# A change to a kernel

A Trainium2 kernel in raw Bass. Each change is traced through the code before it is run; then its result is given, and at the end why.

## The inputs

From the reference program:

~~~python
D_MODEL = 1024
BATCH = 1
SEQ = 256
DEPTH = 2
N_MIXERS = 2
N_ATTN_LAYERS = (DEPTH + 1) // 2
N_HGRN_LAYERS = DEPTH // 2
ATT_HEADS = 16
ATT_HEAD_DIM = 64
ATT_KV_HEADS = 2
Q_LORA_RANK = 256
IDX_HEADS = 8
IDX_DIM = 128
INDEX_TOPK = 256
Q_BLOCK = 128
ATT_KV_DIM = ATT_KV_HEADS * ATT_HEAD_DIM
ATT_IN_DIM = Q_LORA_RANK + 2 * ATT_KV_DIM + IDX_DIM + IDX_HEADS
HGRN_EXPAND = 128
HGRN_HEADS = D_MODEL // HGRN_EXPAND
HGRN_F_DIM = HGRN_HEADS * HGRN_EXPAND
HGRN_V_DIM = D_MODEL // HGRN_HEADS
HGRN_CHUNK = 64
HGRN_IN_DIM = 2 * HGRN_F_DIM + D_MODEL + D_MODEL
D_FF = -(-8 * D_MODEL // (3 * 256)) * 256
ROPE_THETA = 500000.0
ATT_ROT_DIM = ATT_HEAD_DIM // 4
IDX_ROT_DIM = IDX_DIM // 4
DEEPNORM_ALPHA = (2 * DEPTH) ** 0.25
DEEPNORM_BETA = (8 * DEPTH) ** -0.25
LN_EPS = 1e-5
RMS_EPS = 1e-6
DEPTH_2 = 1
N_HEADS = 16
HEAD_DIM = D_MODEL // N_HEADS
D_FF_2 = ((8 * D_MODEL // 3 + 255) // 256) * 256
CONV_WIDTH = 3
MOBA_BLOCK = 256
MOBA_TOPK = 3
MOBA_QCHUNK = 32
def setup_inputs(seed=0):
    out = dict(first_inputs(seed))
    for name, value in second_inputs(seed + 1).items():
        if name != "x":
            out[name + "_2"] = value
    return out
def setup_inputs(seed=0):
    import zlib
    import numpy as np
    out = dict(_drawn_inputs(seed))
    spreads = {}
    factors = {'att_g_cq': 8.0,
     'att_g_ik': 8.0,
     'att_b_ik': 8.0,
     'hgrn_lb_logits': 4.135,
     'hgrn_g_norm': 8.0,
     'attn_norm_2': 7.371,
     'ffn_norm_2': 3.898,
     'conv_b_2': 3.909,
     'final_norm_2': 2.871}
    for name, (base, spread) in spreads.items():
        noise = np.random.default_rng([zlib.crc32(name.encode()), seed]).standard_normal(out[name].shape)
        drawn = base * np.exp(spread * noise) if base else spread * noise
        out[name] = __import__('jax').numpy.asarray(drawn.astype(out[name].dtype))
    for name, factor in factors.items():
        out[name] = (out[name] * factor).astype(out[name].dtype)
    return out
~~~

## The kernel

This version passes the check below. Parts that the changes do not touch are left out, as marked.

~~~python
from contextlib import ExitStack
import numpy as np
import concourse.bass as bass
from concourse import mybir
F32 = mybir.dt.float32
F32R = mybir.dt.float32r
I32 = mybir.dt.int32
U8 = mybir.dt.uint8
ALU = mybir.AluOpType
ACT = mybir.ActivationFunctionType
AXX = mybir.AxisListType.X
P = 128
T = 256
RT = T // P
D = 1024
KT = D // P
HALF = D // 2
# ... lines 18 to 32 left out
HH, DH = 8, 128
CHUNK = 64
PAIRS = 8
OUT_AFTER = (2, 4, 6, 7)
LEVELS = 7
MASKED = 4
# ... lines 39 to 58 left out
def weight_units(w):
# ... lines 60 to 62 left out
    def down(m, tiles):
        v = m.rearrange("(t p) n -> p t n", p=P)
        return [[(0, 2, D, v[:, 2 * j:2 * j + 2, :])] for j in range(tiles // 2)]
    w_in = w["att_w_in"]
    a = up(w_in, 0)
# ... lines 68 to 74 stand in the diff
    for c in (0, 2, 4, 1, 3, 5):
        m += up(w["w_qkv_2"], 512 * c)
    m += down(w["w_o_2"], 8)
    return a, h, m
N_A, N_H, N_M, N_F = 9, 20, 16, 3 * NFF
U_IN, U_IQ, U_UQ, U_AO = 0, 3, 4, 5
U_F0 = N_A
U_H = U_F0 + N_F
U_HO = U_H + 16
U_F1 = U_H + N_H
U_M = U_F1 + N_F
# ... lines 86 to 88 left out
class Chain:
    def __init__(self, eng, sem):
        self.eng, self.sem, self.n = eng, sem, 0
# ... lines 92 to 95 left out
    def __call__(self, ins):
        self.eng.wait_ge(self.sem, self.mark(ins))
def build(nc, w, out):
    ctx = ExitStack()
    with ctx:
        def sb(name, shape, dt=F32):
            return ctx.enter_context(nc.sbuf_tensor(name, shape, dt))
        sems = {}
        def S(name):
            if name not in sems:
                sems[name] = ctx.enter_context(nc.semaphore(name))
            return sems[name]
# ... lines 108 to 112 left out
        h = sb("h", [P, RT, D])
# ... lines 114 to 117 left out
        gvec = sb("gvec", [P, D])
# ... lines 119 to 125 left out
        work = sb("work", [P, 24500])
# ... lines 127 to 129 left out
        def flat(ap):
            return ap.rearrange("p a b -> p (a b)")
# ... lines 132 to 142 left out
        PG = ctx.enter_context(nc.psum_tensor("PG", [P, 2, 512], F32))
        PA = ctx.enter_context(nc.psum_tensor("PA", [P, 4, 512], F32))
        TB = ctx.enter_context(nc.psum_tensor("TB", [P, 2, 512], F32))
# ... lines 146 to 192 left out
        vi = carve(RT, D)
        sg = carve(RT, D)
        fT = carve(HH, T)
        kTh = carve(HH, T)
        qTh = carve(HH, T)
        qd = carve(HH, T)
        decay = [fT]
# ... lines 200 to 203 left out
        oh = qh
        sqh = flat(qd).rearrange("p (a b) -> p a b", a=RT)
        ssq = carve(16)
        gno = carve(DH)
# ... lines 208 to 229 left out
        ev = {}
        n = 0
        turned_p, turned_o = {"": [], "2": []}, {"": [], "2": []}
        for name, k in (("x", 4), ("c0", 2), ("cq", 1), ("ki", 2), ("qi", 4), ("q", 4), ("heads", ""),
                        ("n1", 4), ("f0", 2 * NFF), ("n2", 4), ("hf", 4), ("hk", 4), ("hq", 4), ("ho", 4), ("n3", 4),
                        ("f1", 2 * NFF), ("y1", 4), ("q2a", 2), ("k2a", 2), ("heads", "2"),
                        ("y2", 4), ("f2", 2 * NFF)):
            if name == "heads":
                for p in range(PAIRS):
                    turned_p[k] += [n, n + 1]
                    n += 2
                    if p == 2 and k:
                        ev["q2b"], ev["k2b"] = n, n + 2
# ... lines 243 to 247 left out
            ev[name] = n
            n += k
        def bc(row, n_):
            return bass.AP(row.tensor, row.offset, [[0, n_]] + [list(x) for x in row.ap])
# ... lines 252 to 261 left out
        def freed(eng, e):
            eng.wait_ge(bank_free(e), e // 2 + 1)
        def quarter(q):
            return slice(q * UNIT // 4, (q + 1) * UNIT // 4)
        def rope(eng, link, x, heads, half, c0):
            n_ = heads * half
            cos = trig[:, :, 0, c0:c0 + half].unsqueeze(2).broadcast_to([P, RT, heads, half])
            sin = trig[:, :, 1, c0:c0 + half].unsqueeze(2).broadcast_to([P, RT, heads, half])
            x1, x2 = x[:, :, :, 0:half], x[:, :, :, half:2 * half]
            r = [t[:, :, 0:n_].rearrange("p r (g c) -> p r g c", g=heads) for t in (rt1, rt2, rt3, rt4)]
            eng.tensor_tensor(r[0], x1, cos, ALU.mult)
            eng.tensor_tensor(r[1], x2, sin, ALU.mult)
            eng.tensor_tensor(r[2], x2, cos, ALU.mult)
# ... lines 275 to 285 stand in the diff
                if u >= RING:
                    sp.wait_ge(S("w_used"), u - RING + 1)
            def load(u):
                slot_free(u)
                for o, t, c, view in units[u]:
# ... lines 291 to 297 left out
            def load_down(slot, i, down):
                dst = raw[:, slot, :].rearrange("p (t c) -> p t c", t=2)
                v = down.rearrange("(g t p) n -> p g t n", p=P, t=2)[:, bass.ds(i, 1), :, :]
                sp.dma_start(dst, v.rearrange("p g t n -> p (g t) n")).then_inc(S(f"w_loaded{slot}"), 16)
            def ffn(U, gate, val, down):
# ... lines 303 to 305 left out
                for i in range(1, NFF):
# ... lines 307 to 312 left out
                    load_down(u % RING, i - 1, down)
                slot_free(U + N_F - 1)
                load_down((U + N_F - 1) % RING, NFF - 1, down)
            hv = w["x"].rearrange("(r p) n -> p r n", p=P)
            sp.dma_start(h[:, 0, :], hv[:, 0, :]).then_inc(S("x_loaded0"), 16)
            for u in range(2):
                _, tiles, cols, view = units[u][0]
                for g, landed_ in enumerate((f"first_loaded{u}", f"w_loaded{u}")):
                    dst = raw[:, u, g * UNIT // 2:(g + 1) * UNIT // 2].rearrange("p (t c) -> p t c", c=cols)
# ... lines 322 to 328 left out
            ffn(U_F1, *w["ffn1"])
# ... lines 330 to 338 left out
        def _(pool):
# ... lines 340 to 381 left out
            pool.dma_start(rel_dram, relv[0:HQ, :].unsqueeze(1).broadcast_to([HQ, P, REL_W]))\
# ... lines 383 to 389 left out
            for f in range(2):
                pool.wait_ge(S("q_a"), f + 1)
                q_half = qr[:, :, f * HALF:(f + 1) * HALF].rearrange("p r (g c) -> p r g c", g=HQ // 2)
# ... lines 393 to 409 left out
            pool.dma_start(gno, bc(w["hgrn_g_norm"], P)).then_inc(S("lb_loaded"), 16)
# ... lines 411 to 413 left out
            hf = flat(qd)[:, 0:P]
            for n_ in range(MASKED):
                m = 1 << n_
# ... lines 417 to 419 left out
                v3 = hf.rearrange("p (b q) -> p b q", q=2 * m)
                link(pool.affine_select(out=v3, in_=v3, compare_op=ALU.is_ge, fill=0.0, base=0,
                                        pattern=[[-2 * m, nb], [0, 2 * m]], channel_multiplier=1))
                link(pool.affine_select(out=v3, in_=v3, compare_op=ALU.is_ge, fill=0.0, base=m - 1,
                                        pattern=[[2 * m, nb], [0, 2 * m]], channel_multiplier=-1))
# ... lines 425 to 432 stand in the diff
                power(C_LN[2][r])
            load_gb(3)
            pool.dma_start(gatt, bc(w["attn_norm_2"], P)).then_inc(S("gatt"), 16)
            for k in C_YLN + C_YRMS:
                power(k)
# ... lines 438 to 446 left out
            def gate_value(i):
                freed(pool, ev["f2"] + 2 * i + 1)
# ... lines 449 to 456 left out
        for u in range(U_ALL + RING):
            two = any(U <= u < U + N_F and (u - U < 2 or ((u - U) % 3 != 1 and u != U + N_F - 1))
                      for U in (U_F0, U_F1, U_F2))
# ... lines 460 to 463 left out
        def hi(u):
            if u >= U_ALL:
                return
            s, g = u % RING, u % HRING
            nc.scalar.wait_ge(S(f"w_loaded{s}"), landed[u])
            if u >= HRING:
                nc.scalar.wait_ge(S("w_used"), u - HRING + 1)
            n_ = unit_len(u)
            nc.scalar.activation(whi[:, g, 0:n_], raw[:, s, 0:n_], ACT.Copy).then_inc(S("w_hi"), 1)
        def lo(u):
            if u >= U_ALL:
                return
            s, g = u % RING, u % HRING
            n_ = unit_len(u)
            nc.vector.wait_ge(S("w_hi"), u + 1)
            nc.vector.tensor_tensor(wlo[:, s, 0:n_], raw[:, s, 0:n_], whi[:, g, 0:n_].bitcast(F32),
                                    ALU.subtract).then_inc(S("w_lo"), 1)
        def hi_quarter(u, q):
# ... lines 482 to 485 left out
            ins = nc.scalar.activation(whi[:, g, quarter(q)], raw[:, s, quarter(q)], ACT.Copy)
# ... lines 487 to 495 left out
        @block.scalar
        def _(act):
            ac = nc.scalar
            link = Chain(act, S("act_chain"))
            def turned(e):
# ... lines 501 to 508 stand in the diff
                      .then_inc(S("x_hi"), 1)
            def x_hi_rows(name, r):
                for g in range(2):
                    e = ev[name] + 2 * r + g
                    turned(e)
                    ac.activation(xhi[:, 4 * g:4 * g + 4, r * P:(r + 1) * P],
                                  TB[:, e % 2, :].rearrange("p (k c) -> p k c", k=4), ACT.Copy)\
                      .then_inc(S("x_hi"), 1)
            squared = [0]
            def row_squares(r, ready):
                for f in range(2):
# ... lines 520 to 523 left out
                    ac.activation(squares[:, f, :], h[:, r, f * HALF:(f + 1) * HALF], ACT.Square,
                                  accum_out=ve[:, 8 + 2 * r + f:9 + 2 * r + f]).then_inc(S("h_sq"), 1)
            def copy_turned(name, dst, tiles=range(0, KT, 2)):
                for j, k in enumerate(tiles):
                    e = ev[name] + (k // 2 if name in ("hf", "hk") else j)
                    turned(e)
                    ac.activation(flat(dst[:, k:k + 2, :]), TB[:, e % 2, :], ACT.Copy)\
                      .then_inc(bank_free(e), 1)
            def out_hi(tag, g):
                e = turned_o[tag][g]
                turned(e)
                ac.activation(flat(xhi[:, 2 * g:2 * g + 2, :]), TB[:, e % 2, :], ACT.Copy).then_inc(S("x_hi"), 1)
            def attention(tag, probs_made):
                def probs(hd):
                    act.wait_ge(S("amin" + tag), 2 * hd + 2)
                    for r, (a, b) in enumerate(((0, 128), (128, 384))):
                        ac.activation(pr[:, hd % 4, a:b], pr[:, hd % 4, a:b], ACT.Exp, scale=-1.0,
# ... lines 541 to 544 left out
                for p in range(PAIRS):
# ... lines 546 to 550 left out
                    ac.activation(pT[:, hd % 4, :], TB[:, e % 2, 0:384], ACT.Copy).then_inc(S("odd_turned" + tag), 1)
# ... lines 552 to 554 left out
            def ffn(k, U, name):
                T0 = ev[name]
                def f_hi(i):
                    for f in range(2):
                        act.wait_ge(S("t_full"), i * 2 + (T0 + f + 1))
                        ac.activation(fhi[:, f, :], TB[:, (T0 + f) % 2, 0:T], ACT.Copy).then_inc(S("x_hi"), 1)
                def gates(i, u):
# ... lines 562 to 565 left out
                    ac.activation(fe, sums[:, 0:2, 0:FC], ACT.Sigmoid).then_inc(S("gate"), 1)
                def gate_row(r):
                    ac.activation(fe[:, r, :], PG[:, r, 0:FC], ACT.Sigmoid).then_inc(S("gate" if r else "gate_rows"), 1)
                def f_hi_row(r):
                    e = T0 + 2 * (NFF - 1) + r
                    turned(e)
                    ac.activation(xhi[:, 0:2, r * P:(r + 1) * P], TB[:, e % 2, 0:T].rearrange("p (f c) -> p f c", f=2),
                                  ACT.Copy).then_inc(S("x_hi"), 1)
# ... lines 574 to 599 left out
            for u in range(2):
                act.wait_ge(S(f"first_loaded{u}"), 16)
                ac.activation(whi[:, u, first], raw[:, u, first], ACT.Copy).then_inc(S("first_hi"), 1)
                act.wait_ge(S(f"w_loaded{u}"), landed[u])
                ac.activation(whi[:, u, second], raw[:, u, second], ACT.Copy).then_inc(S("w_hi"), 1)
# ... lines 605 to 610 left out
            ac.activation(pin[:, :, 0:512], PG[:, :, :], ACT.Copy).then_inc(S("pin"), 1)
# ... lines 612 to 618 left out
            ac.activation(flat(xhi[:, 0:2, :]), TB[:, ev["cq"] % 2, :], ACT.Copy).then_inc(S("x_hi"), 1)
            hi(5)
            full(U_IQ)
            ac.activation(qi[:, 0, :], flat(PA[:, 0:2, :]), ACT.Copy).then_inc(S("qi_a"), 1)
            e = ev["ki"]
            turned(e)
            ac.activation(flat(kT), TB[:, e % 2, :], ACT.Copy).then_inc(bank_free(e), 1)
            turned(e + 1)
            ac.activation(kiT, TB[:, (e + 1) % 2, 0:T], ACT.Copy).then_inc(bank_free(e + 1), 1)
            copy_turned("qi", qiT)
            hi(6)
            for hd in range(HI):
# ... lines 631 to 633 left out
                ac.activation(relu[:, hd % 2, :], PA[:, hd % 4, 0:384], ACT.Relu).then_inc(S("relu"), 1)
# ... lines 635 to 663 left out
            ac.activation(lb, lb1, ACT.Sigmoid, scale=-1.0).then_inc(S("lb_sig"), 1)
            def gate(dst, j, ps, what):
                ac.activation(dst[:, :, j * HALF:(j + 1) * HALF], ps, ACT.Sigmoid).then_inc(S(what), 1)
            hi(U_H + 3)
            full(U_H + 1)
            gate(kr, 0, PG[:, :, :], "f_sig")
# ... lines 670 to 672 left out
            gate(kr, 1, PA[:, 0:2, :], "f_sig")
# ... lines 674 to 676 left out
            gate(qh, 0, PA[:, 2:4, :], "q_sig")
            hi(U_H + 8)
            copy_turned("hf", fT, (0, 2))
            hi(U_H + 9)
            full(U_H + 7)
            gate(qh, 1, PG[:, :, :], "q_sig")
            copy_turned("hf", fT, (4, 6))
            hi(U_H + 10)
            copy_turned("hk", kTh, (0, 2))
            hi(U_H + 11)
            copy_turned("hk", kTh, (4, 6))
            full(U_H + 9)
            ac.activation(vi[:, :, 0:HALF], PA[:, 0:2, :], ACT.Copy).then_inc(S("vi"), 1)
            hi(U_H + 12)
            copy_turned("hq", qTh)
            hi(U_H + 13)
            def take(i):
                m = 1 << i
                for b in range(4):
                    act.wait_ge(S("lv_full"), 4 * i + b + 1)
                    for o in range(0, P, 2 * m):
                        src = PA[o:o + m, b, 0:4 * CHUNK].rearrange("p (g c) -> p g c", g=4)[:, :, o // 2:o // 2 + m]
                        last = ac.activation(aT[o:o + m, 0:2, 2 * b:2 * b + 2, o + m:o + 2 * m]
                                             , src.rearrange("p (r c) m -> p r c m", r=2), ACT.Copy)
# ... lines 701 to 726 stand in the diff
            x_hi_rows("n3", 1)
            ffn(1, U_F1, "f1")
            hi(U_M + 2)
            normed = lambda r, f: act.wait_ge(S("norm"), 4 * 3 + 2 * r + f + 1)
            row_squares(0, normed)
# ... lines 732 to 735 left out
            def qkv_rows(c):
                full(U_M + 2 * c + 1)
                for r in range(RT):
                    dst = dsts[c % 3][:, r, (c // 3) * HALF:(c // 3 + 1) * HALF]
                    scale = rstd[:, r:r + 1] if c % 3 else ve[:, 4 + r:5 + r]
                    last = ac.activation(dst, PA[:, 2 * (c % 2) + r, :], ACT.Copy, scale=scale)
# ... lines 742 to 796 left out
            def conv_first(i):
# ... lines 798 to 800 left out
                for s in range(2):
                    act.wait_ge(S("t_full"), i * 2 + (T0 + s + 1))
                    for f in range(2):
                        ac.activation(cv[:, 2 * s + f, :], TB[:, (T0 + s) % 2, f * T:(f + 1) * T], ACT.Identity,
                                      scale=cwi[:, 2, s, f:f + 1], bias=cwi[:, 3, s, f:f + 1])\
                          .then_inc(S("conv0"), 1)
            def conv_gate(i):
                freed(act, T0 + 2 * i + 1)
                ac.activation(ce, cv[:, 0:2, :], ACT.Sigmoid).then_inc(S("cgate"), 1)
            def conv_hi(i):
# ... lines 811 to 814 left out
                ac.activation(dst[:, 0:2, :], fhT, ACT.Copy).then_inc(S("c_hi"), 1)
# ... lines 816 to 836 left out
        def _(vec):
# ... lines 838 to 841 left out
            def full(u):
                vec.wait_ge(S("w_used"), u + 1)
            nxhi = [0]
            def lo_of_bank(dst, e, src_hi):
                nxhi[0] += 1
# ... lines 847 to 854 stand in the diff
                    nxhi[0] += 1
                    vec.wait_ge(S("x_hi"), nxhi[0])
                    parts = (z[:, 4 * g:4 * g + 4, r * P:(r + 1) * P] for z in (xlo, xhi))
                    dst, src_hi = parts
                    e = ev[name] + 2 * r + g
                    bank = TB[:, e % 2, :].rearrange("p (k c) -> p k c", k=4)
                    ve_.tensor_tensor(dst, bank, src_hi.bitcast(F32), ALU.subtract).then_inc(bank_free(e), 1)
            def out_lo(tag, g):
                lo_of_bank(flat(xlo[:, 2 * g:2 * g + 2, :]), turned_o[tag][g], flat(xhi[:, 2 * g:2 * g + 2, :]))
            def attention(tag, bias, first_minima):
                def minima(hd):
                    vec.wait_ge(S("logit" + tag), hd // 2 + 1)
                    for r, (a, b) in enumerate(((0, 128), (128, 384))):
                        ve_.tensor_tensor_reduce(pr[:, hd % 4, a:b], PG[:, hd % 2, a:b], bias(hd, r), 1.0, 3e38,
                                                 ALU.add, ALU.min, amin[:, hd, r:r + 1])\
                           .then_inc(S("amin" + tag), 1)
                def turn_out(hd):
                    e = turned_p[tag][hd]
                    turned(e)
                    ve_.tensor_copy(pT[:, hd % 4, :], TB[:, e % 2, 0:384]).then_inc(S("even_turned" + tag), 1)
                def reciprocals(p):
                    heads = slice(2 * p, 2 * p + 2)
                    vec.wait_ge(S("prob" + tag), 4 * p + 4)
                    return link.mark(ve_.reciprocal(arec[:, heads, :], asum[:, heads, :]))
                def output(hd):
                    e = turned_p[tag][hd]
                    vec.wait_ge(S("pv" + tag), hd + 1)
                    ve_.tensor_tensor(orow[:, :, HD * hd:HD * hd + HD],
                                      TB[:, e % 2, 384:512].rearrange("p (r c) -> p r c", r=RT),
                                      arec[:, hd, :].unsqueeze(2).broadcast_to([P, RT, HD]), ALU.mult)\
# ... lines 885 to 980 left out
            def ffn(k, U, name):
                T0 = ev[name]
                x0 = nxhi[0]
                def f_lo(i):
                    for f in range(2):
                        vec.wait_ge(S("x_hi"), i * 2 + (x0 + f + 1))
# ... lines 987 to 1001 left out
                def f_lo_row(r):
                    e = T0 + 2 * (NFF - 1) + r
                    rows = slice(r * P, (r + 1) * P)
                    vec.wait_ge(S("x_hi"), x0 + 2 * NFF - 1 + r)
# ... lines 1006 to 1058 left out
            ve_.tensor_copy(relT[0:BUCKETS, :], TB[0:BUCKETS, e % 2, 0:HQ]).then_inc(bank_free(e), 1)
# ... lines 1060 to 1073 left out
            ve_.tensor_scalar(relv[0:HQ, 0:T], PA[0:HQ, 2, 0:T], -1.0, None, ALU.mult).then_inc(S("relv"), 1)
# ... lines 1075 to 1101 left out
            ve_.tensor_copy(qi[:, 1, :], flat(PA[:, 2:4, :])).then_inc(S("qi_b"), 1)
# ... lines 1103 to 1120 left out
            n_ = 0
            for k in range(TOPK // 8):
                src = score if k == 0 else left
                for find in (True, False):
                    for r, (a, b) in enumerate(((0, 128), (128, 384))):
                        if n_ >= 2:
                            vec.wait_ge(S("topk"), n_ - 1)
# ... lines 1128 to 1132 left out
                        n_ += 1
            vec.wait_ge(S("topk"), n_)
# ... lines 1135 to 1139 left out
            lo(U_F0 + 1)
            add_and_layer_norm(U_AO + 3, 0, "n1")
            lo(U_F0 + 2)
            second_rows = ffn(0, U_F0, "f0")
            add_and_layer_norm(U_F0 + N_F - 1, 1, "n2", second_rows)
            lo(U_H + 2)
            vec.wait_ge(S("lb_sig"), 1)
            link(ve_.tensor_scalar(lb1, lb, -1.0, 1.0, ALU.mult, ALU.add))
            def forget(j):
                cols = slice(j * HALF, (j + 1) * HALF)
                v = kr[:, :, cols]
                lbb = lb[:, cols].unsqueeze(1).broadcast_to([P, RT, HALF])
                lb1b = lb1[:, cols].unsqueeze(1).broadcast_to([P, RT, HALF])
                vec.wait_ge(S("f_sig"), j + 1)
                link(ve_.tensor_tensor(v, v, lb1b, ALU.mult))
                link(ve_.tensor_tensor(lf[:, :, cols], v, lbb, ALU.add))
                ve_.tensor_scalar(v, lf[:, :, cols], -1.0, 1.0, ALU.mult, ALU.add).then_inc(S("kr"), 1)
            def silu(j, ps):
                v = qh[:, :, j * HALF:(j + 1) * HALF]
                vec.wait_ge(S("q_sig"), j + 1)
                ve_.tensor_tensor(v, v, ps, ALU.mult).then_inc(S("qh"), 1)
            lo(U_H + 3)
            forget(0)
            lo(U_H + 4)
            lo(U_H + 5)
            forget(1)
            lo(U_H + 6)
            lo(U_H + 7)
            silu(0, PA[:, 2:4, :])
            lo(U_H + 8)
            lo(U_H + 9)
# ... lines 1171 to 1186 stand in the diff
            def take(i):
                n_ = P if i == MASKED else P // 2
                for b in range(4):
                    if i == MASKED:
                        vec.wait_ge(S("diag_full"), b + 1)
                    else:
                        vec.wait_ge(S("lv_full"), 4 * i + b + 1)
                    for r in range(RT):
                        dst = aT[:, r, 2 * b:2 * b + 2, :]
                        src = PA[:, b, r * 2 * n_:(r + 1) * 2 * n_].rearrange("p (h c) -> p h c", h=2)
                        mk = maskt[:, i, :]
                        if i < MASKED:
                            m = 1 << i
                            dst = dst.rearrange("p h (b s m) -> p h b s m", s=2, m=m)[:, :, :, 1, :]
                            src = src.rearrange("p h (b m) -> p h b m", m=m)
                            mk = mk.rearrange("p (b s m) -> p b s m", s=2, m=m)[:, :, 1, :]
                        for c in range(2):
                            ins = ve_.copy_predicated(dst[:, c], mk, src[:, c])
                    ins.then_inc(S("lv_taken"), 1)
# ... lines 1206 to 1212 stand in the diff
            decayed(0)
            take(0)
            for i in range(2, 7):
                whole(i)
            lo(U_H + 14)
            decayed(1)
            take(1)
            lo(U_H + 15)
            decayed(2)
            take(2)
            lo(U_H + 16)
            decayed(3)
# ... lines 1225 to 1262 stand in the diff
            second_rows = ffn(1, U_F1, "f1")
            def last_layer_norm(r):
                ln_apply(3, r, C_YLN[r])
                vec.wait_ge(S("norm"), 4 * 3 + 2 * (r + 1))
            u = U_F1 + N_F - 1
# ... lines 1268 to 1287 left out
            for u in range(U_M + 2, U_M + 8):
                lo(u)
            vec.wait_ge(S("relb"), 16)
            attention("2", lambda hd, r: relb[:, hd, 128:256] if r == 0 else relb[:, hd, :],
                      lambda: lo(U_M + 8))
            vec.wait_ge(S("w_lo"), U_F2 + 1)
            lo(U_F2 + 1)
# ... lines 1295 to 1362 left out
        def _(pe):
# ... lines 1364 to 1367 left out
            def parts_ready(e):
                freed(pe, e)
            def turn_rows(name, rows, ready=None, events=range(4)):
                for g in events:
                    e = ev[name] + g
                    t_bank(e)
                    if ready:
                        ready(g)
                    for k in range(2):
                        for r in range(RT):
                            last = nc.tensor.transpose(TB[:, e % 2, (2 * k + r) * P:(2 * k + r + 1) * P],
                                                       rows[:, r, (2 * g + k) * P:(2 * g + k + 1) * P], ident[:, :])
                    last.then_inc(S("t_full"), 1)
# ... lines 1381 to 1423 left out
            def up_tiles(u, bank, ks):
                for k in ks:
                    s, t = k // 4, k % 4
                    if t == 0:
                        pe.wait_ge(S("w_lo"), u + s + 1)
                    for r in range(RT):
                        last = products(bank(r), k, r, u + s, slice(t * 512, (t + 1) * 512), k == 0, k == KT - 1)
                    if t == 3:
                        last.then_inc(S("w_used"), 1)
# ... lines 1433 to 1442 left out
            def down(u, k0, first, last_, xh=None, xl=None, between=None):
                pe.wait_ge(S("w_lo"), u + 1)
                def tile(t, r):
                    for f in range(2):
                        ins = products(PA[:, 2 * r + f, :], k0 + t, r, u,
                                       slice(t * D + f * 512, t * D + (f + 1) * 512),
                                       first and t == 0, last_ and t == 1, xh, xl)
                    return ins
                if between:
                    for r in range(RT):
                        for t in range(2):
                            last = tile(t, r)
                        if r == 0:
                            between()
                else:
                    for t in range(2):
                        for r in range(RT):
                            last = tile(t, r)
                last.then_inc(S("w_used"), 1)
            def closing(*units, between=None):
                for r in range(RT):
                    for n_, (u, k0, xh, xl, ready) in enumerate(units):
                        final = n_ == len(units) - 1
                        ready(r)
                        if r == 0:
                            pe.wait_ge(S("w_lo"), u + 1)
                        for f in range(2):
                            for t in range(2):
                                last = products(PA[:, 2 * r + f, :], k0 + t, r, u,
                                                slice(t * D + f * 512, t * D + (f + 1) * 512), False,
                                                final and t == 1, xh, xl)
                            if final:
                                last.then_inc(S("w_used" if r and f else "rows_part"), 1)
                            elif between and r == 0 and f == 0:
                                between()
                        if r and not final:
                            last.then_inc(S("w_used"), 1)
# ... lines 1480 to 1499 left out
            def attention(tag, keys, value, first_logits, turned_first, outputs_made, late=()):
                def logits(p):
                    if p:
                        pe.wait_ge(S("amin" + tag), 4 * p)
                    if p == PAIRS // 2:
                        parts_ready(ev["k2b" if tag else "q"] + (1 if tag else 3))
                    for r, (a, n_) in enumerate(((0, 128), (128, 256))):
                        for c in range(2):
                            rows = slice(HD * c, HD * c + HD)
                            last = mm(PG[:, c, a:a + n_], qT[rows, p, r * P:(r + 1) * P], keys(p)[rows, 0:n_],
                                      start=True, stop=True)
                    last.then_inc(S("logit" + tag), 1)
                def turn(hd):
# ... lines 1513 to 1515 left out
                    for c in range(3):
                        last = nc.tensor.transpose(TB[:, e % 2, c * P:(c + 1) * P],
                                                   pr[:, hd % 4, c * P:(c + 1) * P], ident[:, :])
                    last.then_inc(S("t_full"), 1)
                def pv(hd):
                    e = turned_p[tag][hd]
                    pe.wait_ge(S(("odd_turned" if hd % 2 else "even_turned") + tag), hd // 2 + 1)
                    o = TB[:, e % 2, 384:512]
# ... lines 1524 to 1539 left out
                    if p in late:
                        logits(p + 2)
                    if p in OUT_AFTER[:3]:
                        turn_out_rows(tag, OUT_AFTER.index(p))
            def out_closing(U, tag):
# ... lines 1545 to 1556 stand in the diff
                def step(i):
                    turn(i - 1)
                    up(U + 3 * i - 1, bank)
                    hidden_ready(i - 1)
                    down(U + 3 * i + 1, 0, False, False, fhi, flo)
                up(U + 2, bank, lambda: turn(0), tiles)
                hidden_ready(0)
                down(U + 4, 0, True, False, fhi, flo)
# ... lines 1565 to 1567 left out
                if turn_last is None:
                    up(U + 3 * NFF - 4, bank)
                    hidden_ready(NFF - 2)
                    down(U + 3 * NFF - 2, 0, False, False, fhi, flo, between=lambda: turn(NFF - 1))
                    hidden_ready(NFF - 1)
                    closing((U + N_F - 1, 0, None, None, lambda r: None))
                    return
                u = U + 3 * NFF - 4
                for r in range(RT):
                    for k in range(KT):
# ... lines 1578 to 1582 left out
                        last = products(bank(r), k, r, u + s, slice(t * 512, (t + 1) * 512), k == 0, k == KT - 1)
# ... lines 1584 to 1588 left out
                closing((U + N_F - 2, 0, fhi, flo, lambda r: turn_last(1) if r else None),
                        (U + N_F - 1, 0, None, None, last_ready))
            def swiglu(k, U, name, x_name, ready):
                T0 = ev[name]
                def turn(i):
                    pe.wait_ge(S("hidden"), i + (k * NFF + 1))
                    for f in range(2):
                        t_bank(T0 + 2 * i + f)
                        for r in range(RT):
                            last = nc.tensor.transpose(TB[:, (T0 + f) % 2, r * P:(r + 1) * P],
# ... lines 1599 to 1614 left out
            turn_and_up(U_IN, lambda r: PG[:, r, :], "x", h, lambda r, g: pe.wait_ge(S(f"x_loaded{r}"), 16))
# ... lines 1616 to 1618 left out
            nc.tensor.transpose(TB[0:BUCKETS, e % 2, 0:HQ], relrow[0:HQ, :], ident[0:HQ, 0:HQ]).then_inc(S("t_full"), 1)
# ... lines 1620 to 1629 left out
            mm(PA[0:HQ, 2, 0:T], relT[0:BUCKETS, :], hot[0:BUCKETS, :], start=True, stop=True).then_inc(S("reldist"), 1)
# ... lines 1631 to 1656 left out
            for hd in range(HI):
# ... lines 1658 to 1660 left out
                mm(PA[:, hd % 4, 128:384], qiT[:, hd, P:T], kiT, start=True, stop=True).then_inc(S("iscore"), 1)
# ... lines 1662 to 1669 left out
            turn_rows("q", qr, lambda g: pe.wait_ge(S("q_r"), 1), range(2))
            parts_ready(ev["q"] + 1)
            def first_logits():
                turn_rows("q", qr, lambda g: pe.wait_ge(S("q_r"), 2), range(2, 4))
                keep_warm(WARM)
            def keep_warm(n_):
                for _ in range(n_):
                    mm(PA[:, 0, :], xhi[:, 4, 0:P], flat(xhi[:, 4:6, :]), start=True, stop=True)
# ... lines 1678 to 1692 left out
            turn_and_up(U_H, lambda r: PG[:, r, :], "n2", h, lambda r, g: pe.wait_ge(S("norm"), 4 + 2 * r + g + 1))
            up(U_H + 2, lambda r: PA[:, r, :])
            up(U_H + 4, lambda r: PA[:, 2 + r, :])
            gate_bank, turn_bank, low = lambda r: PG[:, r, :], lambda r: TB[:, r, :], lambda r: PA[:, r, :]
            pe.wait_ge(S("f_sig"), 1)
            up_tiles(U_H + 6, gate_bank, range(4))
            pe.wait_ge(S("kr"), 1)
            turn_tiles("hf", lf, (0, 2))
            up_tiles(U_H + 6, gate_bank, range(4, 8))
# ... lines 1702 to 1704 left out
            up_tiles(U_H + 8, low, range(3))
            turn_tiles("hk", kr, (0, 2))
            up_tiles(U_H + 8, low, range(3, 6))
            turn_tiles("hk", kr, (4, 6))
            up_tiles(U_H + 8, low, range(6, 8))
            pe.wait_ge(S("qh"), 2)
            turn_rows("hq", qh)
            up_tiles(U_H + 10, gate_bank, range(2))
            parts_ready(ev["hq"] + 3)
            pe.wait_ge(S("vi"), 1)
            pe.wait_ge(S("hconst"), 1)
            for b in range(4):
                for r in range(RT):
                    for c in range(2):
                        rows = slice(r * P, (r + 1) * P)
                        last = mm(PA[:, b, (2 * r + c) * P:(2 * r + c + 1) * P],
# ... lines 1721 to 1728 stand in the diff
                        pe.wait_ge(S("lv_copied"), 4 * (i - MASKED - 1) + b + 1)
                    for r in range(RT):
                        for c in range(2):
                            rows = slice(r * P, (r + 1) * P)
                            late = qd[:, 2 * b + c, rows].rearrange("p (b s m) -> p b s m", s=2, m=1 << i)[:, :, 1, :]
                            o = (2 * r + c) * CHUNK
                            last = mm(PA[:, b, o:o + CHUNK], kTh[:, 2 * b + c, rows], late, start=True, stop=True)
                    last.then_inc(S("lv_full"), 1)
            up_tiles(U_H + 10, gate_bank, range(2, 5))
            level(0)
            up_tiles(U_H + 10, gate_bank, range(5, 8))
            level(1)
            up_tiles(U_H + 12, turn_bank, range(3))
            level(2)
# ... lines 1743 to 1776 stand in the diff
            up(U_M + 2, upper)
            pe.wait_ge(S("qkv"), 1)
            up_tiles(U_M + 4, lower, range(4))
            turn_tiles("q2a", q2, (0, 2))
            up_tiles(U_M + 4, lower, range(4, 6))
            pe.wait_ge(S("qkv"), 2)
            turn_tiles("k2a", k2, (0, 2))
            up_tiles(U_M + 4, lower, range(6, 8))
            parts_ready(ev["k2a"] + 1)
            def turned_first(p):
                if p == 0:
                    up_tiles(U_M + 6, upper, range(4, 8))
                if p == 1:
                    up_tiles(U_M + 8, lower, range(4, 8))
                if p == 2:
                    up_tiles(U_M + 10, upper, range(2, 3))
                if p == 3:
                    up_tiles(U_M + 10, upper, range(6, 8))
# ... lines 1795 to 1804 left out
            def outputs_made(p):
                if p == 0:
                    pe.wait_ge(S("qkv"), 3)
                    up_tiles(U_M + 8, lower, range(4))
                if p == 1:
                    pe.wait_ge(S("qkv"), 4)
                    up_tiles(U_M + 10, upper, range(2))
                if p == 2:
                    up_tiles(U_M + 10, upper, range(3, 4))
                    turn_tiles("q2b", q2, (4, 6))
                    up_tiles(U_M + 10, upper, range(4, 5))
                    pe.wait_ge(S("qkv"), 5)
                    turn_tiles("k2b", k2, (4, 6))
                    up_tiles(U_M + 10, upper, range(5, 6))
# ... lines 1819 to 1865 left out
~~~

## The check

Each version is built for the chip and then run in the instruction-level simulator with its race detector on. The run must end, and the outputs must be finite and agree with the reference within bounds. A version can fail by a data race, a semaphore race, a deadlock, NaN or inf, wrong values, a read of memory that it has not written, or a refusal by the build. The simulator fills memory that was never written with NaN and refuses most reads of bytes that still belong to an earlier tile.

## Change 1, to the kernel above

~~~diff
--- before.py
+++ after.py
@@ -68,7 +68,7 @@
     a.append([(0, 8, IN_COLS - 512, w_in.rearrange("(t p) n -> p t n", p=P)[:, :, 512:IN_COLS])])
     a += down(w["att_w_iq"], 2) + down(w["att_w_uq"], 2) + down(w["att_w_o"], 8)
     h = []
-    for c in (2, 3, 0, 1, 4, 5, 6, 7):
+    for c in (2, 3, 0, 1, 4, 6, 7, 5):
         h += up(w["hgrn_w_in"], 512 * c)
     h += down(w["hgrn_w_o"], 8)
     m = []
@@ -275,11 +275,6 @@
             link(eng.tensor_tensor(r[3], x1, sin, ALU.mult))
             eng.tensor_tensor(x1, r[0], r[1], ALU.subtract)
             return eng.tensor_tensor(x2, r[2], r[3], ALU.add)
-        def out_gates(eng, link, r):
-            g = sg[:, r, :]
-            link(eng.tensor_tensor(g, g, flat(fT)[:, r * D:(r + 1) * D], ALU.mult))
-            gv = g.rearrange("p (g c) -> p g c", c=DH)
-            return eng.tensor_tensor(gv, gv, gno.unsqueeze(1).broadcast_to([P, HH, DH]), ALU.mult)
         @block.sync
         def _(sp):
             def slot_free(u):
@@ -425,8 +420,6 @@
                 link(pool.tensor_copy(maskt[:, n_, :], hf))
             link(pool.tensor_copy(maskt[:, MASKED, :], ident[:, :]))
             pool.memset(aT[:, 0:2, :, :], 0.0).then_inc(S("hconst"), 1)
-            pool.wait_ge(S("g_sig"), 1)
-            out_gates(pool, link, 0).then_inc(S("sg"), 1)
             for b in range(4):
                 power(C_HEADS + b)
             for r in range(RT):
@@ -501,8 +494,8 @@
                 act.wait_ge(S("t_full"), e + 1)
             def full(u):
                 act.wait_ge(S("w_used"), u + 1)
-            def x_hi(name, k=4):
-                for g in range(k):
+            def x_hi(name, parts=range(4)):
+                for g in parts:
                     e = ev[name] + g
                     turned(e)
                     ac.activation(flat(xhi[:, 2 * g:2 * g + 2, :]), TB[:, e % 2, :], ACT.Copy)\
@@ -701,26 +694,32 @@
                     last.then_inc(S("lv_copied"), 1)
             hi(U_H + 14)
             full(U_H + 11)
-            ac.activation(vi[:, :, HALF:D], PG[:, :, :], ACT.Copy).then_inc(S("vi"), 1)
+            ac.activation(sg[:, :, 0:HALF], PG[:, :, :], ACT.Copy).then_inc(S("g_raw"), 1)
             hi(U_H + 15)
             hi(U_H + 16)
             full(U_H + 13)
-            ac.activation(sg[:, :, 0:HALF], TB[:, :, :], ACT.Copy).then_inc(S("g_raw"), 1)
+            ac.activation(sg[:, :, HALF:D], TB[:, :, :], ACT.Copy).then_inc(S("g_raw"), 1)
+            act.wait_ge(S("g_raw"), 2)
+            ac.activation(flat(fT), flat(sg), ACT.Sigmoid).then_inc(S("g_sig"), 1)
+            take(4)
             hi(U_H + 17)
-            take(4)
-            hi(U_H + 18)
             take(5)
             take(6)
+            def squares_of(b, bank):
+                act.wait_ge(S("ho"), b + 1)
+                ac.activation(flat(sqh)[:, b * 512:(b + 1) * 512], bank, ACT.Square).then_inc(S("ho_sq"), 1)
+            for b in range(2):
+                squares_of(b, PA[:, b, :])
+            hi(U_H + 18)
             full(U_H + 15)
-            ac.activation(sg[:, :, HALF:D], PG[:, :, :], ACT.Copy).then_inc(S("g_raw"), 1)
-            act.wait_ge(S("g_raw"), 2)
-            ac.activation(flat(fT), flat(sg), ACT.Sigmoid).then_inc(S("g_sig"), 1)
-            for b in range(4):
-                act.wait_ge(S("ho"), b + 1)
-                ac.activation(flat(sqh)[:, b * 512:(b + 1) * 512], PA[:, b, :], ACT.Square)\
-                  .then_inc(S("ho_sq"), 1)
-            x_hi("ho")
-            for u in range(U_HO + 3, U_F1 + 2):
+            ac.activation(vi[:, :, HALF:D], PG[:, :, :], ACT.Copy).then_inc(S("vi"), 1)
+            x_hi("ho", (0,))
+            for b in range(2):
+                squares_of(2 + b, PG[:, b, :])
+            x_hi("ho", (1,))
+            hi(U_HO + 3)
+            x_hi("ho", (2, 3))
+            for u in range(U_HO + 4, U_F1 + 2):
                 hi(u)
             hi(U_F1 + 2)
             x_hi_rows("n3", 0)
@@ -847,8 +846,8 @@
                 vec.wait_ge(S("x_hi"), nxhi[0])
                 ve_.tensor_tensor(dst, TB[:, e % 2, 0:dst.shape[1]], src_hi.bitcast(F32), ALU.subtract)\
                    .then_inc(bank_free(e), 1)
-            def x_lo(name, k=4):
-                for g in range(k):
+            def x_lo(name, parts=range(4)):
+                for g in parts:
                     lo_of_bank(flat(xlo[:, 2 * g:2 * g + 2, :]), ev[name] + g, flat(xhi[:, 2 * g:2 * g + 2, :]))
             def x_lo_rows(name, r):
                 for g in range(2):
@@ -1171,16 +1170,21 @@
             silu(1, PG[:, :, :])
             lo(U_H + 10)
             lo(U_H + 11)
-            def pairs(z, i):
-                return flat(z).rearrange("p (b s m) -> p b s m", s=2, m=1 << i)
-            def spread(i, s, a=0, b=None):
-                d = flat(decay[i]).rearrange("p (b s) -> p b s", s=2)[:, a:b, s:s + 1]
+            def spread(i, s, part):
+                d = half(decay[i], part).rearrange("p (b s) -> p b s", s=2)[:, :, s:s + 1]
                 return d.broadcast_to([P, d.shape[1], 1 << i])
+            def half(z, part):
+                z = flat(z)
+                n_ = z.shape[1] // 2
+                return z[:, part * n_:(part + 1) * n_]
+            def pairs(z, i, part):
+                return half(z, part).rearrange("p (b s m) -> p b s m", s=2, m=1 << i)
             def decayed(i):
-                vec.wait_ge(S("lv_full"), 4 * (i + 1))
-                q_, k_ = pairs(qd, i)[:, :, 1, :], pairs(kTh, i)[:, :, 0, :]
-                ve_.tensor_tensor(q_, q_, spread(i, 0), ALU.mult)
-                ve_.tensor_tensor(k_, k_, spread(i, 1), ALU.mult).then_inc(S("lv_x"), 1)
+                for part in range(2):
+                    vec.wait_ge(S("lv_full"), 4 * i + 2 * part + 2)
+                    q_, k_ = pairs(qd, i, part)[:, :, 1, :], pairs(kTh, i, part)[:, :, 0, :]
+                    ve_.tensor_tensor(q_, q_, spread(i, 0, part), ALU.mult)
+                    ve_.tensor_tensor(k_, k_, spread(i, 1, part), ALU.mult).then_inc(S("lv_x"), 1)
             def whole(i):
                 d = flat(decay[i - 1]).rearrange("p (b s) -> p b s", s=2)
                 link(ve_.tensor_tensor(flat(decay[i]), d[:, :, 0], d[:, :, 1], ALU.mult))
@@ -1206,7 +1210,8 @@
             lo(U_H + 12)
             vec.wait_ge(S("hconst"), 1)
             freed(vec, ev["hq"] + 3)
-            ve_.tensor_tensor(flat(qd), flat(qTh), flat(fT), ALU.mult).then_inc(S("lv_x"), 1)
+            for part in range(2):
+                ve_.tensor_tensor(half(qd, part), half(qTh, part), half(fT, part), ALU.mult).then_inc(S("lv_x"), 1)
             take(MASKED)
             lo(U_H + 13)
             whole(1)
@@ -1225,38 +1230,53 @@
             take(3)
             lo(U_H + 17)
             decayed(4)
+            vec.wait_ge(S("g_sig"), 1)
+            link(ve_.tensor_tensor(flat(sg), flat(sg), flat(fT), ALU.mult))
             decayed(5)
-            vec.wait_ge(S("lv_full"), 4 * LEVELS)
-            q_ = qd[:, :, 3 * CHUNK:T]
-            ve_.tensor_tensor(q_, q_, decay[6][:, :, 2:3].broadcast_to([P, HH, CHUNK]), ALU.mult)
-            k_ = kTh[:, :, 0:CHUNK]
-            ve_.tensor_tensor(k_, k_, decay[6][:, :, 1:2].broadcast_to([P, HH, CHUNK]), ALU.mult)\
-               .then_inc(S("lv_x"), 1)
+            gv = flat(sg).rearrange("p (g c) -> p g c", c=DH)
+            link(ve_.tensor_tensor(gv, gv, gno.unsqueeze(1).broadcast_to([P, RT * HH, DH]), ALU.mult))
+            for part in range(2):
+                vec.wait_ge(S("lv_full"), 4 * (LEVELS - 1) + 2 * part + 2)
+                hs = slice(4 * part, 4 * part + 4)
+                q_ = qd[:, hs, 3 * CHUNK:T]
+                ve_.tensor_tensor(q_, q_, decay[6][:, hs, 2:3].broadcast_to([P, 4, CHUNK]), ALU.mult)
+                k_ = kTh[:, hs, 0:CHUNK]
+                ve_.tensor_tensor(k_, k_, decay[6][:, hs, 1:2].broadcast_to([P, 4, CHUNK]), ALU.mult)\
+                   .then_inc(S("lv_x"), 1)
             for b in range(2):
                 vec.wait_ge(S("lv_cross"), b + 1)
                 ve_.tensor_copy(flat(aT[:, 2, 4 * b:4 * b + 4, :]), TB[:, b, :]).then_inc(S("aT2"), 1)
-            vec.wait_ge(S("g_sig"), 1)
-            link(out_gates(ve_, link, 1))
-            for b in range(4):
+            def mean_squares(b):
                 vec.wait_ge(S("ho_sq"), b + 1)
                 link(ve_.tensor_reduce(ssq[:, 4 * b:4 * b + 4],
                                        flat(sqh)[:, b * 512:(b + 1) * 512].rearrange("p (g c) -> p g c", g=4),
                                        AXX, ALU.add))
                 ve_.tensor_scalar(ve[:, 4 * b:4 * b + 4], ssq[:, 4 * b:4 * b + 4], 1.0 / DH, RMS_EPS,
                                   ALU.mult, ALU.add).then_inc(S("ve"), 1)
-            vec.wait_ge(S("sg"), 1)
-            for b in range(4):
+            def gated(b, bank):
                 vec.wait_ge(S("rstd"), C_HEADS + b + 1)
                 for r in range(RT):
                     for c in range(2):
                         hd, g = 2 * b + c, 4 * b + 2 * r + c
                         cols = slice(hd * DH, (hd + 1) * DH)
                         ins = ve_.scalar_tensor_tensor(
-                            out=oh[:, r, cols], in0=PA[:, b, (2 * r + c) * P:(2 * r + c + 1) * P],
+                            out=oh[:, r, cols], in0=bank[:, (2 * r + c) * P:(2 * r + c + 1) * P],
                             scalar=rstd[:, g:g + 1], in1=sg[:, r, cols], op0=ALU.mult, op1=ALU.mult)
                 ins.then_inc(S("oh"), 1)
-            x_lo("ho")
-            for u in range(U_HO + 2, U_F1 + 2):
+            mean_squares(0)
+            mean_squares(1)
+            gated(0, PA[:, 0, :])
+            gated(1, PA[:, 1, :])
+            x_lo("ho", (0,))
+            lo(U_HO + 2)
+            mean_squares(2)
+            mean_squares(3)
+            x_lo("ho", (1,))
+            gated(2, PG[:, 0, :])
+            gated(3, PG[:, 1, :])
+            lo(U_HO + 3)
+            x_lo("ho", (2, 3))
+            for u in range(U_HO + 4, U_F1 + 2):
                 lo(u)
             add_and_layer_norm(U_HO + 3, 2, "n3")
             lo(U_F1 + 2)
@@ -1545,12 +1565,6 @@
                 closing((U + 2, 4, None, None, lambda r: parts_ready(turned_o[tag][2])),
                         (U + 3, 6, None, None, lambda r: parts_ready(turned_o[tag][3])),
                         between=lambda: turn_out_rows(tag, 3))
-            def out_proj(U, name):
-                for j in range(2):
-                    parts_ready(ev[name] + j)
-                    down(U + j, 2 * j, j == 0, False)
-                closing((U + 2, 4, None, None, lambda r: parts_ready(ev[name] + 2)),
-                        (U + 3, 6, None, None, lambda r: parts_ready(ev[name] + 3)))
             def ffn(U, x_name, rows, ready, turn, hidden_ready, tiles, turn_last=None, last_ready=None):
                 bank = lambda r: PG[:, r, :]
                 turn_and_up(U, lambda r: PA[:, r, :], x_name, rows, ready)
@@ -1721,8 +1735,8 @@
                                   kTh[:, 2 * b + c, rows], qTh[:, 2 * b + c, rows], start=True, stop=True)
                 last.then_inc(S("diag_full"), 1)
             def level(i):
-                pe.wait_ge(S("lv_x"), i + 1)
                 for b in range(4):
+                    pe.wait_ge(S("lv_x"), 2 * i + b // 2 + 1)
                     if i <= MASKED:
                         pe.wait_ge(S("lv_taken"), 4 * i + b + 1)
                     else:
@@ -1743,34 +1757,47 @@
             up_tiles(U_H + 12, turn_bank, range(3, 6))
             level(3)
             up_tiles(U_H + 12, turn_bank, range(6, 8))
-            pe.wait_ge(S("vi"), 2)
+            level(4)
+            pe.wait_ge(S("g_raw"), 1)
             up_tiles(U_H + 14, gate_bank, range(1))
-            level(4)
-            up_tiles(U_H + 14, gate_bank, range(1, 4))
             level(5)
-            up_tiles(U_H + 14, gate_bank, range(4, 6))
+            up_tiles(U_H + 14, gate_bank, range(1, 2))
             level(6)
-            up_tiles(U_H + 14, gate_bank, range(6, 8))
-            pe.wait_ge(S("lv_x"), LEVELS + 1)
-            pe.wait_ge(S("g_raw"), 1)
+            up_tiles(U_H + 14, gate_bank, range(2, 3))
+            pe.wait_ge(S("g_raw"), 2)
             for b in range(2):
+                pe.wait_ge(S("lv_x"), 2 * LEVELS + b + 1)
                 for c in range(4):
                     last = mm(TB[:, b, c * P:(c + 1) * P], kTh[:, 4 * b + c, 0:P], qd[:, 4 * b + c, P:T],
                               start=True, stop=True)
                 last.then_inc(S("lv_cross"), 1)
-            for b in range(4):
-                pe.wait_ge(S("lv_copied"), 4 * (LEVELS - MASKED))
-                pe.wait_ge(S("aT2"), 2)
+            up_tiles(U_H + 14, gate_bank, range(3, 4))
+            def outputs(b, bank):
+                pe.wait_ge(S("lv_copied"), 4 * (LEVELS - MASKED - 1) + b + 1)
                 for c in range(2):
                     hd = 2 * b + c
                     cols = slice(hd * DH, (hd + 1) * DH)
-                    o0, o1 = (PA[:, b, (2 * r + c) * P:(2 * r + c + 1) * P] for r in range(RT))
+                    o0, o1 = (bank[:, (2 * r + c) * P:(2 * r + c + 1) * P] for r in range(RT))
                     mm(o0, aT[:, 0, hd, :], vi[:, 0, cols], start=True, stop=True)
                     mm(o1, aT[:, 2, hd, :], vi[:, 0, cols], start=True, stop=False)
                     last = mm(o1, aT[:, 1, hd, :], vi[:, 1, cols], start=False, stop=True)
                 last.then_inc(S("ho"), 1)
-            turn_rows("ho", oh, lambda g: pe.wait_ge(S("oh"), g + 1))
-            out_proj(U_HO, "ho")
+            pe.wait_ge(S("aT2"), 1)
+            for b in range(2):
+                outputs(b, PA[:, b, :])
+            up_tiles(U_H + 14, gate_bank, range(4, 8))
+            pe.wait_ge(S("aT2"), 2)
+            turn_rows("ho", oh, lambda g: pe.wait_ge(S("oh"), g + 1), (0,))
+            pe.wait_ge(S("vi"), 2)
+            for b in range(2):
+                outputs(2 + b, PG[:, b, :])
+            turn_rows("ho", oh, lambda g: pe.wait_ge(S("oh"), g + 1), (1,))
+            for j in range(2):
+                parts_ready(ev["ho"] + j)
+                down(U_HO + j, 2 * j, j == 0, False)
+            turn_rows("ho", oh, lambda g: pe.wait_ge(S("oh"), g + 1), (2, 3))
+            closing((U_HO + 2, 4, None, None, lambda r: parts_ready(ev["ho"] + 2)),
+                    (U_HO + 3, 6, None, None, lambda r: parts_ready(ev["ho"] + 3)))
             swiglu(1, U_F1, "f1", "n3", lambda r, g: pe.wait_ge(S("norm"), 4 * 2 + 2 * r + g + 1))
             lower, upper = lambda r: PA[:, r, :], lambda r: PA[:, 2 + r, :]
             turn_and_up(U_M, lower, "y1", orow, lambda r, g: pe.wait_ge(S("y1_rows"), 2 * r + g + 1))
~~~

### Trace

1. Hunks in order.
 - `weight_units`: `hgrn_w_in` column order becomes 2,3,0,1,4,6,7,5.
 - `out_gates` is removed, along with Pool's `g_sig` wait and `sg` increment.
 - ACT: `x_hi` takes parts. U_H+10/11 go to `sg` low, U_H+12/13 to `sg` high, and the sigmoid into `fT` moves before `take(4)`. `squares_of` is split over PA0/1 and PG0/1. `vi` high comes from U_H+14/15.
 - Vector: `x_lo` takes parts; `decayed`, the first `qd` product and the last scaling are split in halves (`lv_x` doubles). Both gate products move to Vector, and `mean_squares`/`gated` are interleaved.
 - PE: `out_proj` is removed. `level` waits per half, levels are placed differently around U_H+14, outputs 2/3 go to PG, and `turn_rows("ho")` is split.

2. Does each column block reach its own buffer? Block 4 is U_H+8 (vi low), as before. Block 6 is U_H+10 in PG, read after `full(U_H + 11)` into `sg[:, :, 0:HALF]`. Block 7 is U_H+12 in TB, read after `full(U_H + 13)` into `sg` high. Block 5 is U_H+14 in PG, read after `full(U_H + 15)` into `vi` high. The columns agree with the 512-wide order q,q,f,f,v,v,g,g. PG is rewritten by U_H+14 only after `g_raw` 1, and TB by the cross products only after `g_raw` 2.

3. `lv_x` counts. The first products give 1, 2; `decayed(0..5)` give 3..14; the last scaling gives 15, 16. `level(0)` waits 1,1,2,2; `level(3)` waits 7,7,8,8; `level(6)` waits 13,13,14,14. The cross products wait `2 * LEVELS + b + 1` = 15, 16. All match.

4. Overwrite of `qd`/`kTh` while PE reads? `decayed(0)` part 0 waits `lv_full` 2, which covers b=0,1 (heads 0..3); `half(z, 0)` is 1024 of 2048 elements, again heads 0..3. Part 1 waits 4. `decayed(5)` waits 22 and 24; the last scaling waits 26 and 28. Vector's own read-after-write also closes: `lv_full` 4i+2 was reached only after PE saw `lv_x` 2i+1, the previous write of that half. Shapes at i=5: half of `decay[5]` is 32, 16 pairs; the `qd` half is 1024/64 = 16 pairs. At i=0, 512 against 512.

5. `fT` is `decay[0]`, and ACT now overwrites it earlier. Has Vector finished with it? The sigmoid follows `full(U_H + 13)`, whose increment comes from U_H+12 tiles 6 and 7, after `level(3)` in PE order. `level(3)` needed `lv_x` 8, the end of `decayed(2)`. The readers, the first product, `whole(1)` and `decayed(0)`, come earlier on Vector's FIFO. Their reads are finished.

6. Can `hi(U_H + 17)` after `take(4)` hang? Vector stands at `lo(U_H + 17)` before `decayed(4)`, so PE cannot pass `level(5)`; `w_used` is then U_H+14. The wait is U_H+18-HRING, so HRING of 4 or more is needed, and its definition is left out. The passing code fixes a bound: there `hi(U_H + 18)` stood before `take(5)`, while PE could not go past `level(6)` without `take(5)`, leaving `w_used` at U_H+15. It needed U_H+19-HRING, hence HRING >= 4. The same argument on loading gives RING >= 4. `take(4)` itself needs `level(4)`, whose `lv_x` 9,10 and `lv_taken` 17..20 come from `decayed(3)` and `take(3)`, both before `lo(U_H + 17)`. No cycle.

7. Later weight units. `hi(U_H + 18)` needs at most U_H+15, supplied by `up_tiles(U_H + 14, gate_bank, range(3, 4))` before the outputs. `hi(U_HO + 3)` needs at most U_H+16, complete before `turn_rows` part 0. `hi(U_HO + 4)` and `hi(U_HO + 5)` need at most U_HO+1 and U_HO+2, from the two `down` calls.

8. Gate products on Vector. `wait_ge(S("g_sig"), 1)` precedes `sg * fT`, which is linked; the `gno` product over [P,16,128] equals `flat(sg)` and is linked too. ACT's sigmoid depends on neither `decayed(4)` nor later Vector work. Vector's earlier `gno` use also stood behind `g_sig`; the line that ties `lb_loaded` to it is left out, and the chain is not shortened for Vector. No remaining line waits on `sg`.

9. Outputs 0,1. `lv_copied` 9 and 10 are `take(6)` for b=0,1, so PA0/1 are read out and aT heads 0..3 complete. `aT2` 1 covers `aT[:, 2, 0:4]`. `vi` low was waited before the diagonal. Outputs 2,3 wait `lv_copied` 11,12, `aT2` 2 and `vi` 2; the last also frees PG0/1. PG accumulation of U_H+14 is split only by writes to PA, so its bits survive; `o0` closes before `o1` starts in each bank.

10. `sqh` aliases `qd`. ACT's first square waits `ho` 1, issued after both cross products on PE, and matmuls complete in order. Those cross products waited `lv_x` 16, so Vector's writes are done too.

11. Does `x_hi("ho", (0,))` overwrite `xhi[:, 0:2]` while U_H+14 still reads it? ACT passes `full(U_H + 15)` first, so all eight tiles are used. `x_lo` waits for that x_hi. TB: the turn follows `aT2` 2, so Vector's bank copies are over.

12. Walk of the interleave. PE turn 0 needs `oh` 1: squares 0, mean 0, Pool power, `gated(0)`; none needs a later PE step. ACT goes vi, x_hi 0, then squares 2,3 after `ho` 3,4. PE reaches those after `vi` 2. Vector does x_lo 0, `lo(U_HO + 2)` (its hi already issued), means 2,3, x_lo 1. Turn 1 needs `oh` 2, already given. `lo(U_HO + 3)` needs ACT after x_hi 1, which Vector does not block. Turns 2,3 need `oh` 3,4 and banks freed by x_lo 0,1. No cycle.

13. Bank reuse. `down(U_HO)` writes PA0..3. PA0/1 were last read by `gated(0)`, `gated(1)`; turn 1 waited `oh` 2. PA2/3 were released by `lv_copied` 11,12. PG0 is read by ACT, then by Vector after `rstd`, while PE writes PG1 or PA. PG's next writer follows `oh` 4. No two engines meet in a bank.

14. Names. Printed `x_hi`/`x_lo` callers pass tuples; calls with an integer in left-out lines cannot be seen, nor other uses of `out_proj`. `half`, `pairs`, `spread` are resolved at call time, after definition.

15. Weighing: no fault found in the printed lines. The riskiest new access is the early sigmoid into `fT`, closed by `full(U_H + 13)` behind `level(3)`; next is the `hi(U_H + 17)` placement, closed by the HRING bound. The forecast is that the version should pass.

Verdict before the run: it passes the check (chance of passing: 87 in 100).

### Result

The version passed the check. It also gave the right result on a Trainium2 chip.

## Why change 1 passed

A near version failed with a data race:

~~~text
RaceCondition: Single-core race (core 0)
READ(work) without proper synchronization with prior op WRITE(work) which is Activation instruction #225, but this READ is only synchronized with Activation instructions through #224.
Prior Instruction I-1124 : ACT Activation wait:S[lv_full]>=25 out=[dt.float32@work_set+20544:[[24500, 64], [1024, 2], [128, 2], [1, 64]]] in=[dt.float32@PA_set:[[2048, 64], [1, 256]], 0, 1, 0] func=ActivationFunctionType.Copy  update:S[lv_copied]++1
[cut]
~~~

From that version to this one:

~~~diff
--- before.py
+++ after.py
@@ -1774,5 +1774,5 @@
             up_tiles(U_H + 14, gate_bank, range(3, 4))
             def outputs(b, bank):
-                pe.wait_ge(S("lv_copied"), 4 * (LEVELS - MASKED - 2) + b + 1)
+                pe.wait_ge(S("lv_copied"), 4 * (LEVELS - MASKED - 1) + b + 1)
                 for c in range(2):
                     hd = 2 * b + c
~~~

The place that could most easily have broken is the read of `aT` in `outputs`. ACT fills it in `take(4)`, `take(5)` and `take(6)`, which raise `lv_copied` to 1–4, 5–8 and 9–12. `outputs(b, bank)` waits for `4 * (LEVELS - MASKED - 1) + b + 1`, that is 9, 10, 11, 12, so bank b of `take(6)` has landed.

The near version waits for 5, 6, 7, 8, met already by `take(5)`. Its message names an ACT copy waiting `S[lv_full]>=25`, which is 4·6+0+1: `take(6)`, b = 0, raising `lv_copied`. Its 64-wide block is the m = 64 one. The reader is cut; likely it is the first matmul group in `outputs(0)` that reads `aT`. The two counts differ by exactly four, one level.

No other wait helps `outputs(0)`: `aT2` 1 follows `lv_cross`, and behind it the Vector scaling waits only `lv_full` 26 and 28, PE completions that say nothing about ACT's copy.

The rule comes from the message and from the skill's overview page: engines run in parallel and are ordered only by semaphores. The same wait guards PA, which `outputs` overwrites while ACT could still be copying from it. What the near version would do on a chip is not run.

The trace in hindsight. Step 9 decided it: it recounts `lv_copied` 9 and 10, then 11 and 12, as `take(6)`, the point the near version breaks.

Step 9 is false in "split only by writes to PA": the cross products write TB between tiles 2 and 3 of `U_H + 14`. PG's bits still survive, TB being other banks.

Step 8 is false in "the chain is not shortened for Vector": `g_sig` moved from behind `full(U_H + 15)` to behind `full(U_H + 13)`.

Steps 6, 8 and 14 rested on left-out lines: the ring sizes (7 takes over the bound of 6), the `lb_loaded` link and unseen callers. The simulator pass and the right chip result settle that the build succeeds and the run ends; the race detector found no unordered `gno` read.

To carry over. When a cumulative semaphore wait is loosened from one final total to a per-bank count, recount which level's increment each value names, and check that it, or another wait, covers the last writer of every block read and the last reader of the bank overwritten.
